# A change to a kernel

A Trainium2 kernel in raw Bass. Each change is traced through the code before it is run; then its result is given, and at the end why.

## The inputs

From the reference program:

~~~python
D_MODEL = 1024
BATCH = 1
SEQ = 512
DEPTH = 2
N_MIXERS = 2
HEAD_DIM = 128
N_MAIN_HEADS = 12
N_MEM_HEADS = 4
N_MEM = 256
INNER = (N_MAIN_HEADS + N_MEM_HEADS) * HEAD_DIM
MAIN_W = N_MAIN_HEADS * HEAD_DIM
MEM_W = N_MEM_HEADS * HEAD_DIM
RET_KEY_DIM = HEAD_DIM // 2
BLOCK_Q = 128
RET_CHUNK = 128
ROPE_BASE = 10000.0
EPS = 1e-6
NEG = -1e30
FOX_IN = 3 * MAIN_W + N_MAIN_HEADS + MEM_W + INNER
RET_IN = 2 * N_MAIN_HEADS * RET_KEY_DIM + MAIN_W + MEM_W + INNER
N_FOX = len(range(0, DEPTH, N_MIXERS))
N_RET = len(range(1, DEPTH, N_MIXERS))
DEPTH_2 = 1
GRID_W = 64
CTX_LEN = 256
D_HYENA = 512
D_GLA = D_MODEL - D_HYENA
GLA_HEADS = 4
GLA_DK = D_GLA // 2
GLA_DV = D_GLA
GLA_HEAD_DK = GLA_DK // GLA_HEADS
GLA_HEAD_DV = GLA_DV // GLA_HEADS
GATE_RANK = 16
GATE_NORMALIZER = 16.0
GLA_CHUNK = 64
SHORT_CONV = 3
FILTER_EMB = 33
FILTER_BANDS = (FILTER_EMB - 1) // 2
FILTER_HIDDEN = 64
FAST_DECAY_PCT = 0.3
SLOW_DECAY_PCT = 1.5
DECAY_TARGET = 1e-2
D_FF = 4 * D_MODEL
def setup_inputs(seed=0):
    out = dict(first_inputs(seed))
    for name, value in second_inputs(seed + 1).items():
        if name != "x":
            out[name + "_2"] = value
    return out
def setup_inputs(seed=0):
    import zlib
    import numpy as np
    out = dict(_drawn_inputs(seed))
    spreads = {}
    factors = {'mem_norm_g': 8.0,
     'ctx_2': 3.322,
     'c_ctx_2': 4.573,
     'conv_b_2': 4.389,
     'gk_w_fwd_2': 3.048,
     'gk_b_fwd_2': 8.0,
     'gk_w_bwd_2': 4.036,
     'gk_b_bwd_2': 8.0,
     'gla_norm_2': 8.0,
     'norm_mlp_2': 3.795}
    for name, (base, spread) in spreads.items():
        noise = np.random.default_rng([zlib.crc32(name.encode()), seed]).standard_normal(out[name].shape)
        drawn = base * np.exp(spread * noise) if base else spread * noise
        out[name] = __import__('jax').numpy.asarray(drawn.astype(out[name].dtype))
    for name, factor in factors.items():
        out[name] = (out[name] * factor).astype(out[name].dtype)
    return out
~~~

## The kernel

This version passes the check below. Parts that the changes do not touch are left out, as marked.

~~~python
import math
from contextlib import ExitStack
import numpy as np
import concourse.bass as bass
from concourse import mybir
ALU = mybir.AluOpType
ACT = mybir.ActivationFunctionType
AX = mybir.AxisListType
F32 = mybir.dt.float32
F32R = mybir.dt.float32r
BF16 = mybir.dt.bfloat16
U32 = mybir.dt.uint32
KB = 1024
BASE = 16640
NRAW, NW = 5, 3
T = 512
MAGIC = 12582912.0
TWO_PI_HI = 6.28125
TWO_PI_LO = 2.0 * math.pi - 6.28125
PI_BELOW = 3.1415925
PAR = {}
_at = 0
# ... lines 23 to 27 left out
NPAR = _at
class Count:
    def __init__(self, sem):
        self.sem, self.n = sem, 0
class Line:
    def __init__(self, count):
        self.count, self.work, self.seen = count, [], {}
    def wait(self, *marks):
        for c, v in marks:
            if self.seen.get(c, 0) < v:
                self.seen[c] = v
                self.work.append((None, c.sem, v))
    def quiet(self, f, *a, after=(), **k):
        self.wait(*after)
        self.work.append((f, a, k, None, 0))
    def do(self, f, *a, after=(), **k):
        self.wait(*after)
        self.count.n += 1
        self.work.append((f, a, k, self.count.sem, 1))
        return (self.count, self.count.n)
    def dma(self, f, dst, src, count, after=()):
        self.wait(*after)
        count.n += 16
        self.work.append((f, (dst, src), {}, count.sem, 16))
        return (count, count.n)
    def replay(self, eng):
        for w in self.work:
            if w[0] is None:
                eng.wait_ge(w[1], w[2])
            else:
                i = w[0](*w[1], **w[2])
                if w[3] is not None:
                    i.then_inc(w[3], w[4])
# ... lines 61 to 63 left out
    def __init__(self, ap):
        self.ap, self.free = ap, ()
def weight_plan():
    plan = []
    def pair(w, k0, k1, cols):
        for k in range(k0, k1, 4):
            plan.append(("w", w, k, cols))
    def ada(i):
        plan.append(("ada", i // 8, i % 8, None))
# ... lines 73 to 106 left out
    def up(g):
        for n in range(4):
            pair("up", 0, 8, (1024 * g + 256 * n,))
    def down(g):
        for n in range(4):
            pair("down", 8 * g, 8 * g + 8, (256 * n,))
# ... lines 113 to 118 left out
def program(nc, a, out):
    with ExitStack() as stack:
        build(nc, a, out, stack)
def build(nc, a, out, stack):
    V, S, G, PE, SP = nc.vector, nc.scalar, nc.gpsimd, nc.tensor, nc.sync
    sems = []
    def count(name):
        c = Count(stack.enter_context(nc.semaphore(name)))
        sems.append(c)
        return c
    def at(name, shape, kb, dt=F32, extra=0):
        return nc.alloc_sbuf_tensor_at(name, shape, dt, offset=BASE + int(kb * KB) + extra)
    pe, dve, act, pool, sp = (Line(count("s_" + n)) for n in ("pe", "dve", "act", "pool", "sp"))
    s_raw = [count("s_raw%d" % i) for i in range(NRAW)]
    s_x, s_par = count("s_x"), count("s_par")
    s_mem = [count("s_mem%d" % i) for i in range(2)]
    s_sw = [count("s_sw%d" % i) for i in range(4)]
    s_d = [count("s_d%d" % i) for i in range(2)]
    s_c = [count("s_c%d" % i) for i in range(12)]
    s_out = count("s_out")
    psum = stack.enter_context(nc.psum_tensor("banks", [128, 8, 512], F32))
    raw = at("raw", [128, NRAW, 1024], 0)
    wh = at("wh", [128, NW, 1024], 20, F32R)
    wl = at("wl", [128, NW, 1024], 32, F32R)
    X = at("X", [128, 8, T], 44)
    HH = at("HH", [128, 8, T], 60, F32R)
    HL = at("HL", [128, 8, T], 76, F32R)
    OH = at("OH", [128, 16, T], 92, F32R)
    OL = at("OL", [128, 16, T], 124, F32R)
# ... lines 148 to 162 left out
    def P(name, i=0, n=1):
        o = PAR[name][0] + i
        return par[:, o:o + n]
    def copy(dst, src, after=()):
        return act.do(S.activation, dst, src, ACT.Copy, after=after)
    def copy_scaled(dst, src, scale, after=()):
        return act.do(S.activation, dst, src, ACT.Copy, scale=scale, after=after)
    def afn(dst, src, f, after=(), **k):
        return act.do(S.activation, dst, src, f, after=after, **k)
    def tt(dst, x, y, op, after=()):
        return dve.do(V.tensor_tensor, dst, x, y, op, after=after)
    def ts(dst, x, s1, s2, op0, op1=None, after=()):
        if op1 is None:
            return dve.do(V.tensor_scalar, dst, x, s1, None, op0, after=after)
        return dve.do(V.tensor_scalar, dst, x, s1, s2, op0, op1, after=after)
    def stt(dst, x, s, y, op0, op1, after=()):
        return dve.do(V.scalar_tensor_tensor, out=dst, in0=x, scalar=s, in1=y, op0=op0, op1=op1, after=after)
    def vcopy(dst, src, after=()):
        return dve.do(V.tensor_copy, dst, src, after=after)
    def mm(dst, w, x, start, stop, after=(), mark=False):
        f = pe.do if mark else pe.quiet
        return f(PE.matmul, dst, w, x, start=start, stop=stop, skip_group_check=True, after=after)
    def tr(dst, x, after=(), mark=False):
        f = pe.do if mark else pe.quiet
        return f(PE.transpose, dst, x, ident[:, :], after=after)
    bank = [Bank(psum[:, i, :]) for i in range(8)]
    lot = [0]
    def halves(t, h_dst, l_dst, after, bias=None):
        if bias is None:
            m = copy(h_dst, t, after=after)
            lot[0] += 1
            if lot[0] % 3:
                return pool.do(G.tensor_tensor, l_dst, t, h_dst.bitcast(F32), ALU.subtract, after=[m, *after])
            return tt(l_dst, t, h_dst.bitcast(F32), ALU.subtract, after=[m, *after])
        m = afn(h_dst, t, ACT.Identity, bias=bias, after=after)
        return stt(l_dst, t, bias, h_dst.bitcast(F32), ALU.add, ALU.subtract, after=[m, *after])
# ... lines 199 to 207 left out
    def load_raw():
        i = st["raw"]
        if i >= len(plan):
            return
        st["raw"] += 1
        s = i % NRAW
        landed[i] = sp.dma(SP.dma_start, raw[:, s, :], a["wst"][i], s_raw[s], after=raw_free[s])
    def ada_reduce(which, dst, bias):
        def go():
            m = ada_mark[which]
            b = [bank[6], bank[7]]
            for h in range(2):
                for j in range(4):
                    k = tr(b[h].ap[:, 128 * j:128 * j + 128], ada_acc[which][:, 512 * h + 128 * j:512 * h + 128 * j + 128],
                           after=[m, *b[h].free], mark=(j == 3))
                r = dve.do(V.tensor_reduce, dst[:, 4 * h:4 * h + 4],
                           b[h].ap.rearrange("p (j q) -> p j q", j=4), AX.X, ALU.add, after=[k])
                b[h].free = [r]
            ada_free[which] = [k]
            ada_done.append(tt(dst, dst, bias, ALU.add, after=[r]))
# ... lines 228 to 246 left out
    def split_next():
# ... lines 248 to 260 left out
        m1 = copy(wh[:, q, :], raw[:, s, :], after=[m, *w_free[q]])
        m2 = pool.do(G.tensor_tensor, wl[:, q, :], raw[:, s, :], wh[:, q, :].bitcast(F32), ALU.subtract, after=[m1])
        raw_free[s] = [m2]
        ready[u] = m2
        load_raw()
        return True
    def take():
        u = st["take"]
        st["take"] += 1
        while st["nsplit"] <= u + 2 and split_next():
            pass
        while later and later[0][0] <= u:
            later.pop(0)[1]()
        return u % NW, ready[u]
    def release(q, m):
        w_free[q] = [m]
    def features(xh, xl, kts, n, first, last, after, banks, slot=None):
# ... lines 278 to 293 left out
    def tokens(xh, xl, nt_tok, kh, after, banks, slot=None):
# ... lines 295 to 309 left out
    def unit_f(xh, xl, n=T, after=(), banks=None):
        banks = banks or bank[0:2]
        for kh in range(2):
            features(xh, xl, range(4 * kh, 4 * kh + 4), n, kh == 0, kh == 1, after, banks)
    def unit_t(xh, xl, n=4, after=(), banks=None):
        banks = banks or bank[0:2]
        for kh in range(2):
            q, m, e = tokens(xh, xl, n, kh, after, banks)
            release(q, e)
    def take_128():
        q, m = take()
        w = [wh[:, q, :].rearrange("p (k n) -> p k n", k=8), wl[:, q, :].rearrange("p (k n) -> p k n", k=8)]
        return q, m, w
    def slot_128(q, m, w, xh, xl, n, after, b):
        for k in range(8):
            mm(b.ap[:, 0:n], w[0][:, k, :], xh[:, k, 0:n], k == 0, False, after=[m, after[k] if after else m, *b.free])
            mm(b.ap[:, 0:n], w[0][:, k, :], xl[:, k, 0:n], False, False)
            e = mm(b.ap[:, 0:n], w[1][:, k, :], xh[:, k, 0:n], False, k == 7, mark=(k == 7))
        b.done = e
        return e
    C0 = 167.5
    T1, T2 = at("T1", [128, T], C0 + 30), at("T2", [128, T], C0 + 32)
    R = at("R", [128, T], C0 + 38)
    ACC = at("ACC", [128, T], C0 + 24)
    one = eps[:, 1:2]
    M = {}
    tfree = [[], []]
    turn = [0]
    def temp():
        turn[0] += 1
        i = turn[0] % 2
        return i, (T1, T2)[i], tfree[i]
    def add_square(t, n, first, after):
        i, q, tf = temp()
        m = afn(q[:, 0:n], t, ACT.Square, after=[*after, *tf])
        if first:
            m = vcopy(ACC[:, 0:n], q[:, 0:n], after=[m, *M.get("acc free", [])])
        else:
            m = tt(ACC[:, 0:n], ACC[:, 0:n], q[:, 0:n], ALU.add, after=[m, M["acc"]])
        tfree[i] = [m]
        M["acc"] = m
    def rstd(src, after, n, dim, dst, dst_free, b):
        e = mm(b.ap[:, 0:n], ones[:, :], src, True, True, after=[*after, *b.free, M["cst"]], mark=True)
        m = afn(dst, b.ap[:, 0:n], ACT.Ln, after=[e, M["eps"], *dst_free], scale=1.0 / dim, bias=eps[:, 0:1])
        b.free = [m]
        return e, afn(dst, dst, ACT.Exp, after=[m], scale=-0.5)
    def acc_rstd(n, free=()):
        e, m = rstd(ACC[:, 0:n], [M["acc"]], n, 1024, R[:, 0:n], [*M.get("R free", []), *free], bank[6])
        M["acc free"] = [e]
        return m
    def normed(src, g, rm, n, xh, xl, after, bias=None, ks=range(8)):
        ms = []
        for k in ks:
            i, t, tf = temp()
            m = stt(t[:, 0:n], src[:, k, 0:n], g(k), R[:, 0:n], ALU.mult, ALU.mult, after=[rm, *tf, *after])
            h = halves(t[:, 0:n], xh[:, k, 0:n], xl[:, k, 0:n], [m, *after], None if bias is None else bias(k))
            tfree[i] = [h]
            ms.append(h)
        if ms:
            M["R free"] = [m]
        return Tiles(ms)
    MX = at("MX", [128, 8, 256], 148)
    MH, ML = at("MH", [128, 8, 256], 124, F32R), at("ML", [128, 8, 256], 132, F32R)
    maskf = at("maskf", [128, 128], 183.5)
    RM = at("RM", [128, 256], C0 + 8)
# ... lines 375 to 385 left out
    for _ in range(NRAW - 3):
        load_raw()
    m = dve.do(V.memset, eps[:, 0:1], 1e-6)
    M["eps"] = dve.do(V.memset, one, 1.0)
    mem_h = Tiles()
    for k in range(8):
# ... lines 392 to 399 left out
    def mem_rstd():
        e, m = rstd(ACC[:, 0:256], [M["acc"]], 256, 1024, RM[:, :], [], bank[6])
        for t in range(2):
            e = mm(bank[7].ap[:, t:t + 1], ACC[:, 128 * t:128 * t + 128], ones[:, 0:1], t == 0, t == 1,
                   after=[*bank[7].free], mark=(t == 1))
        m2 = afn(rcol[:, 0:2], bank[7].ap[:, 0:2], ACT.Ln, after=[e], scale=1.0 / 1024, bias=eps[:, 0:1])
        bank[7].free = [m2]
        M["acc free"] = [e]
        return m, afn(rcol[:, 0:2], rcol[:, 0:2], ACT.Exp, after=[m2], scale=-0.5)
# ... lines 409 to 440 left out
    OFF = {0: 0, 1: T, 3: 896, 2: 1024}
    BK = {0: 2, 1: 3, 3: 3, 2: 4}
# ... lines 443 to 445 left out
    CB, CT = at("CB", [128, T], C0 + 26), at("CT", [128, T], C0 + 28)
    QSCALE = 1.0 / math.sqrt(128.0)
    mx, nmx, sm, rs = small["mx"], small["nmx"], small["sum"], small["rs"]
    def region(j):
        o = 0 if j != 3 else 384
        return bank[BK[j]], bank[BK[j]].ap[:, o:o + T - 128 * j]
    def gate_in(j, after, dst):
        i, t, tf = temp()
        m = afn(t[:, :], bank[j].ap, ACT.Tanh, after=[bank[j].done, *tf], scale=0.5)
        m = stt(dst, t[:, :], 1.0, bank[j].ap, ALU.add, ALU.mult, after=[m, *after])
        tfree[i] = [m]
        bank[j].free = [m]
        return m
    def store_v(after):
        es = []
        for t in range(2):
            dst, src = Vt[:, 2 * t:2 * t + 2, :], bank[t].ap.rearrange("p (t n) -> p t n", t=2)
            f = copy if t == 0 else vcopy
            es.append(f(dst, src, after=[bank[t].done, *after]))
            bank[t].free = [es[-1]]
        M["v"] = es
    def attend(h, v, b):
        for j in range(4):
            o = OFF[j]
            n = T - 128 * j
            e = mm(b.ap[:, 128 * j:T], v(j), PT[:, o:o + n], j == 0, j == 3,
                   after=[M["pt", j], *M["v"], *b.free], mark=(j == 3))
        M["o", h] = M["pt read"] = e
        M["v read"] = e
    def finish(tile, gate, gm, e, b):
        i, t, tf = temp()
        m = stt(t[:, :], b.ap, 0.5, gate, ALU.mult, ALU.mult, after=[e, *gm, *tf])
        b.free = [m]
        h = halves(t[:, :], OH[:, tile, :], OL[:, tile, :], [m])
        tfree[i] = [h]
        M["oh", tile] = h
        M["z read"] = m
    def mem_scores(l, h):
        S4 = Sm.rearrange("p (i m) -> p i m", i=4)
        for i in range(4):
# ... lines 486 to 488 left out
            if i % 2:
                m = dve.do(V.tensor_reduce, mx[:, i - 1:i + 1], b.ap.rearrange("p (i m) -> p i m", i=2), AX.X, ALU.max,
                           after=[e, *M.get("mx free", [])])
        M["q read"] = e
# ... lines 493 to 499 left out
        M["nmx free"] = [x]
        m = dve.do(V.reciprocal, rs[:, 0:4], sm[:, 0:4], after=[x])
        M["sm free"] = [m]
        for i in range(4):
            m2 = ts(S4[:, i, :], S4[:, i, :], rs[:, i:i + 1], None, ALU.mult, after=[m])
        M["s"] = m2
    def mem_turn(h):
        S4 = Sm.rearrange("p (i m) -> p i m", i=4)
        for j in range(2):
            b = bank[(4, 7)[j]]
            for i in range(4):
                e = tr(b.ap[:, 128 * i:128 * i + 128], S4[:, i, 128 * j:128 * j + 128],
                       after=[M["s"], *b.free], mark=(i == 3))
            M["pt", j] = (copy, vcopy)[j](PT[:, T * j:T * j + T], b.ap, after=[e, *M.get("pt readers", [])])
            b.free = [M["pt", j]]
        M["s read"] = [e]
    def mem_attend(l, h):
        b = bank[5]
        for j in range(2):
            e = mm(b.ap, vm[l][:, j, 128 * h:128 * h + 128], PT[:, T * j:T * j + T], j == 0, j == 1,
                   after=[M["pt", j], *b.free], mark=(j == 1))
        M["pt readers"] = [e]
        finish(12 + h, Zt[:, h % 2, :], [M["z", h % 2]], e, b)
# ... lines 523 to 535 left out
    def store_q(j, scale, after):
        b = bank[j]
        M["q", j] = afn(Qt[:, j, :], b.ap, ACT.Copy, after=[b.done, *after], scale=scale)
        b.free = [M["q", j]]
# ... lines 540 to 572 left out
    cb_free = m
    m = dve.do(V.tensor_tensor_scan, CT[:, :], ones[:, 0:1].to_broadcast([128, T]), R[:, :], 0.0, ALU.mult, ALU.add,
               after=[m])
    M["R free"] = [m]
# ... lines 577 to 585 left out
    def fox_scores(h):
# ... lines 587 to 601 left out
        for i in (3, 2, 0, 1):
# ... lines 603 to 606 left out
            free[BK_Q[i]] = [m]
            mr = dve.do(V.tensor_reduce, mx[:, i:i + 1], s, AX.X, ALU.max, after=[m])
            mn = ts(nmx[:, i:i + 1], mx[:, i:i + 1], -1.0, None, ALU.mult, after=[mr, *M["nmx free"]])
            x = afn(s, s, ACT.Exp, bias=nmx[:, i:i + 1], accum_out=sm[:, i:i + 1], after=[mn, *M["sm free"]])
# ... lines 611 to 613 left out
        M["nmx free"] = [x]
        m = dve.do(V.reciprocal, rs[:, 0:4], sm[:, 0:4], after=[x])
        M["sm free"] = [m]
        for i in (3, 2, 0, 1):
# ... lines 618 to 620 left out
    BK_Q = {3: 2, 2: 3, 0: 3, 1: 4}
    OFF_Q = {3: 0, 2: 0, 0: 384, 1: 0}
    OFF_S = {3: 0, 2: T, 0: 896, 1: 1024}
# ... lines 624 to 637 left out
    def main_attend(h, b):
        attend(h, lambda j: Vt[:, j, 128 * (h % 2):128 * (h % 2) + 128], b)
        M["pt readers"] = [M["pt read"]]
    def fox_attend(h):
        main_attend(h, bank[5])
        finish(h, Zt[:, h % 2, :], [M["z", h % 2]], M["o", h], bank[5])
# ... lines 644 to 671 left out
    def next_h(g, bias=None, extra=()):
        rm = acc_rstd(T)
        return normed(X, g, rm, T, HH, HL, [M["x", 7], M["pe"], *extra], bias)
    M["pe"] = bank[1].done
    hs = next_h(lambda k: P("g1", k))
    QA, QB, KR = at("QA", [128, T], C0), at("QB", [128, T], C0 + 2), at("KR", [128, T], C0 + 4)
    QX, KX = at("QX", [128, T], C0 + 6), at("KX", [128, T], C0 + 16)
    QS, KS_ = at("QS", [128, T], C0 + 18), at("KSw", [128, T], C0 + 26)
    DT = [at("D%d" % i, [128, T], C0 + 34 + 2 * i) for i in range(2)]
    SQ = at("SQ", [128, T], C0 + 28)
    COS, SIN = at("COS", [128, T], 144), at("SIN", [128, T], 146)
# ... lines 683 to 686 left out
    def load_d(h):
        if h < 12:
            M["d"][h] = sp.dma(SP.dma_start, DT[h % 2][:, :], a["dec"][h], s_d[h % 2], after=d_free[h % 2])
    layer_mem(1, hs, [M["pe"]])
    for h in range(2):
        load_d(h)
    m = dve.do(V.memset, QA[64:128, :], 0.0, after=[M["pe"], M["acc free"][0]])
    M["zq"] = dve.do(V.memset, QB[0:64, :], 0.0)
    M["sk read"] = M["q read"]
    def rotate(p):
# ... lines 697 to 738 left out
    def ret_attend(h):
        b = bank[(5, 7)[h % 2]]
        main_attend(h, b)
        M["sq"] = afn(SQ[:, :], b.ap, ACT.Square, after=[M["o", h], *M.get("sq free", [M["pe"]])])
    def ret_norm(h):
        e, m = rstd(SQ[:, :], [M["sq"]], T, 128, R[:, :], M["R free"], bank[6])
        M["sq free"] = [e]
        m = tt(R[:, :], R[:, :], Zt[:, h % 2, :], ALU.mult, after=[m, M["z", h % 2]])
        finish(h, R[:, :], [m], m, bank[(5, 7)[h % 2]])
        M["R free"] = [M["z read"]]
# ... lines 749 to 767 left out
    UR, US = at("UR", [128, 4, T], C0), at("US", [128, 4, T], C0 + 8)
    FW = at("FW", [128, 3, 128], C0 + 18)
    FO, FH, EN = at("FO", [128, 1024], 156), at("FH", [128, T], 160), at("EN", [128, T], 162)
    FA, FZ, DEL = at("FA", [128, T], C0 + 26), at("FZ", [128, T], C0 + 34), at("DEL", [128, T], C0 + 36)
# ... lines 772 to 778 left out
    W = FZ
    def filter_layer(l):
        e = mm(bank[2].ap, FW[:, l, :], fs["src"][:, :], True, True, after=[fs["m"], *bank[2].free], mark=True)
        m = ts(FH[:, :], bank[2].ap, P("fb", l), P("fr"), ALU.add, ALU.mult, after=[e, *loads])
        bank[2].free = [m]
        m2 = ts(FA[:, :], FH[:, :], 0.5 / math.pi, MAGIC, ALU.mult, ALU.add, after=[m])
        m2 = ts(FA[:, :], FA[:, :], MAGIC, None, ALU.subtract, after=[m2])
        m = stt(FH[:, :], FA[:, :], -TWO_PI_HI, FH[:, :], ALU.mult, ALU.add, after=[m2])
        m = stt(FH[:, :], FA[:, :], -TWO_PI_LO, FH[:, :], ALU.mult, ALU.add, after=[m])
        m = ts(FH[:, :], FH[:, :], PI_BELOW, -PI_BELOW, ALU.min, ALU.max, after=[m])
        fs["m"] = afn(FH[:, :], FH[:, :], ACT.Sin, after=[m])
        fs["src"], fs["w"] = FH, [e]
    def filter_taps(t):
# ... lines 792 to 798 left out
        if t == 0:
            m1 = dve.do(V.memset, A1[0:1, :], 0.0, after=[m1])
        tt(UR[:, t, :], FA[:, :], A1[:, :], ALU.add, after=[m1, m0, M["v read"], M["z read"]])
        m = tt(US[:, t, :], FA[:, :], A1[:, :], ALU.subtract)
# ... lines 803 to 813 left out
    def filter_norm():
        for c in range(4):
            e = mm(bank[4].ap[:, c:c + 1], EN[:, 128 * c:128 * c + 128], ones[:, 0:1], c == 0, c == 3,
                   after=[M["en"], *bank[4].free], mark=(c == 3))
        m = afn(chs, bank[4].ap[:, 0:4], ACT.Ln, after=[e], bias=eps[:, 0:1])
        bank[4].free = [m]
        m = afn(chs, chs, ACT.Exp, after=[m], scale=-0.5)
        M["chs"] = ts(chs, chs, 2.0 / 1024.0, None, ALU.mult, after=[m])
        fs["en"] = e
# ... lines 823 to 829 left out
    PEL = bank[1].done
    TC, TS = at("TC", [128, 4, T], 124), at("TS", [128, 4, T], 132)
    KRe, KSi = at("KRe", [128, 4, T], 140), at("KSi", [128, 4, T], 148)
    UT = at("UT", [128, 4, T], 156)
    UK = at("UK", [128, 4, T], C0 + 16)
    X1 = at("X1", [128, 2, T], C0 + 26)
    m_tc = sp.dma(SP.dma_start, TC[:, :, :], a["dft"][0], s_c[5], after=[PEL])
    m_ts = sp.dma(SP.dma_start, TS[:, :, :], a["dft"][1], s_c[10])
    rm = acc_rstd(T)
    for k in range(8):
        M["x", k] = stt(X[:, k, :], X[:, k, :], P("gf", k), R[:, :], ALU.mult, ALU.mult, after=[rm, M["x", 7]])
        add_square(X[:, k, :], T, k == 0, [M["x", k]])
    M["R free"] = [M["x", 7]]
    gx, gxc, gx2 = small["gx"], small["gxc"], small["gx2"]
    stt(gx[:, :], mod[:, 8:16], 1.0, P("gmix", 0, 8), ALU.add, ALU.mult, after=ada_done)
    stt(gx2[:, :], mod[:, 32:40], 1.0, P("gmlp", 0, 8), ALU.add, ALU.mult)
    M["gx"] = stt(gxc[:, :], modc[:, 8:16], 1.0, P("gmix", 0, 8), ALU.add, ALU.mult)
    def spectrum(f):
        for d, (tab, y, dst) in enumerate(((TC, UR, KRe), (TS, US, KSi))):
            b = bank[2 + (2 * f + d) % 4]
            for t in range(4):
                e = mm(b.ap, tab[:, t, 128 * f:128 * f + 128], y[:, t, :], t == 0, t == 3,
                       after=[(m_tc, m_ts)[d], m_hp[-1], *b.free], mark=(t == 3))
            m = (copy, vcopy)[d](dst[:, f, :], b.ap, after=[e, m_hp[-1], PEL])
            b.free = [m]
            M["k", f, d] = m
    spectrum(0)
    spectrum(1)
    rm = acc_rstd(T)
    x_h = normed(X, lambda k: gx[:, k:k + 1], rm, T, HH, HL, [PEL, M["gx"]], lambda k: mod[:, k:k + 1])
    spectrum(2)
    spectrum(3)
    for t in range(4):
        e = mm(bank[7].ap[0:1, :], TS[:, t, 0:1], UR[:, t, :], t == 0, t == 3, after=[*bank[7].free], mark=(t == 3))
    M["k", 0, 1] = vcopy(KSi[0:1, 0, :], bank[7].ap[0:1, :], after=[e, M["k", 0, 1]])
    bank[7].free = [M["k", 0, 1]]
    k_done = e
    def conv(j, c, dst, after):
        b3, d3 = (v.rearrange("p (r w) -> p r w", w=64) for v in (bank[j].ap, dst))
        m = afn(dst, bank[j].ap, ACT.Identity, after=[bank[j].done, *after], scale=P("cw", 12 + c), bias=P("cb", c))
        m = stt(d3[:, :, 1:64], b3[:, :, 0:63], P("cw", c), d3[:, :, 1:64], ALU.mult, ALU.add, after=[m])
        m = stt(d3[:, :, 0:63], b3[:, :, 1:64], P("cw", 24 + c), d3[:, :, 0:63], ALU.mult, ALU.add, after=[m])
        bank[j].free = [m]
        return m
    for half in range(2):
        unit_f(HH, HL, T, x_h)
        x1 = [conv(j, 4 + 2 * half + j, X1[:, j, :], [M["acc free"][0], m_hp[-1], k_done]) for j in range(2)]
        unit_f(HH, HL)
        for j in range(2):
            c = 2 * half + j
            i, t, tf = temp()
            m = conv(j, 8 + c, t[:, :], tf)
            m = tt(UT[:, c, :], t[:, :], X1[:, j, :], ALU.mult, after=[m, x1[j], en_read])
            tfree[i] = [m]
            b = bank[2 + c]
            for k in range(4):
                e = tr(b.ap[:, 128 * k:128 * k + 128], UT[:, c, 128 * k:128 * k + 128], after=[m, *b.free], mark=(k == 3))
            M["uk", c] = (copy, vcopy)[j](UK[:, :, 128 * c:128 * c + 128], b.ap.rearrange("p (k q) -> p k q", k=4),
                                          after=[e, k_done])
            b.free = [M["uk", c]]
    us = [M["uk", c] for c in range(4)]
    for f in range(4):
        bs = []
        for d, tab in enumerate((TC, TS)):
            b = bank[2 + (2 * f + d) % 4]
            for t in range(4):
                e = mm(b.ap, tab[:, t, 128 * f:128 * f + 128], UK[:, t, :], t == 0, t == 3,
                       after=[*us, *b.free], mark=(t == 3))
            bs.append((b, e))
        (b0, e0), (b1, e1) = bs
        ks = [M["k", f, 0], M["k", f, 1], k_done]
        m = tt(UR[:, f, :], b0.ap, KRe[:, f, :], ALU.mult, after=[e0, *ks])
        i, t, tf = temp()
        m2 = tt(t[:, :], b0.ap, KSi[:, f, :], ALU.mult, after=[e0, *tf])
        m3 = tt(US[:, f, :], b1.ap, KSi[:, f, :], ALU.mult, after=[e1])
        i2, t2, tf2 = temp()
        m4 = tt(t2[:, :], b1.ap, KRe[:, f, :], ALU.mult, after=[e1, *tf2])
        b0.free, b1.free = [m2], [m4]
        m = pool.do(G.tensor_tensor, KRe[:, f, :], UR[:, f, :], US[:, f, :], ALU.subtract, after=[m4])
        m = pool.do(G.tensor_tensor, KSi[:, f, :], t[:, :], t2[:, :], ALU.add)
        tfree[i] = tfree[i2] = [m]
        if f == 0:
            ts(KRe[0:1, 0, :], UR[0:1, 0, :], 0.5, None, ALU.mult, after=[m])
            y0 = ts(KSi[0:1, 0, :], US[0:1, 0, :], 0.5, None, ALU.mult)
        M["y", f] = m
    m = dve.do(V.memset, TS[:, :, 0:1], 0.0, after=[e1])
    m_nyq = sp.dma(SP.dma_start, TS[0:1, 0, :], a["nyq"], s_c[6], after=[m])
    x0 = []
    for half in range(2):
        unit_f(HH, HL)
        for j in range(2):
            x0.append(conv(j, 2 * half + j, UK[:, 2 * half + j, :], [e1]))
    YH, YL = at("YH", [128, 8, T], 92, F32R), at("YL", [128, 8, T], 108, F32R)
    for c in range(4):
        b = bank[2 + c]
        for d, (y, tab) in enumerate(((KRe, TC), (KSi, TS))):
            for f in range(4):
                e = mm(b.ap, y[:, f, 128 * c:128 * c + 128], tab[:, f, :], d == 0 and f == 0, d == 1 and f == 3,
                       after=[M["y", f], y0, m_nyq, m, *b.free], mark=(f == 3))
        i, t, tf = temp()
        m1 = afn(t[:, :], b.ap, ACT.Copy, after=[e, M["chs"], *tf], scale=chs[:, c:c + 1])
        b.free = [m1]
        m1 = stt(t[:, :], UT[:, c, :], P("hb", c), t[:, :], ALU.mult, ALU.add, after=[m1])
        m1 = tt(t[:, :], t[:, :], UK[:, c, :], ALU.mult, after=[m1, *x0])
        tfree[i] = [halves(t[:, :], YH[:, c, :], YL[:, c, :], [m1])]
        M["yh", c] = tfree[i][0]
    inv_done, x0_read = e, m1
    CX = at("CX", [128, 8, 256], 140)
    CH, CL = at("CH", [128, 8, 256], 124, F32R), at("CL", [128, 8, 256], 132, F32R)
    m_cx = sp.dma(SP.dma_start, CX[:, :, :], a["ctxT"], s_c[7], after=[inv_done])
    qT, kT = at("qT", [128, 2, T], 140), at("kT", [128, 2, T], 144)
    KK, VV = at("KK", [128, 4, 256], 148), at("VV", [128, 4, T], 152)
    GR, GW = at("GR", [128, T], 160), at("GW", [128, 2, 256], 162)
    OG, LG = at("OG", [128, 4, T], C0), at("LG", [128, 2, 4, 256], C0 + 8)
    KC, VC = at("KC", [128, 2, 256], C0 + 16), at("VC", [128, 2, T], C0 + 18)
    LC, GC = at("LC", [128, 2, 2, 256], C0 + 22), at("GC", [128, 256], C0 + 26)
    MS = at("MS", [128, 6, 128], C0 + 34)
    unit_f(HH, HL)
    for j in range(2):
        M["og", j] = gate_in(j, [M["y", 3], y0], OG[:, j, :])
    for k in range(8):
        add_square(CX[:, k, :], 256, k == 0, [m_cx, x0_read])
    rm = acc_rstd(256)
    c_h = normed(CX, lambda k: gxc[:, k:k + 1], rm, 256, CH, CL, [inv_done, M["gx"]], lambda k: modc[:, k:k + 1])
    cx_read = M["R free"][0]
    wide = [x0_read, cx_read, M["acc free"][0]]
    m_gw = sp.dma(SP.dma_start, GW[:, :, :], a["gkw"], s_c[8], after=wide)
    m_ms = sp.dma(SP.dma_start, MS[:, :, :], a["masks"], s_c[9])
    unit_f(HH, HL)
    for j in range(2):
        m = act.do(S.activation, qT[:, j, :], bank[j].ap, ACT.Copy, scale=0.125, after=[bank[j].done, cx_read])
        bank[j].free = [m]
        M["qT", j] = m
    q, m, w = take_128()
    slot_128(q, m, w, HH, HL, T, (), bank[0])
    e = slot_128(q, m, w, CH, CL, 256, c_h, bank[1])
    release(q, e)
    m = copy(GR[:, :], bank[0].ap, after=[bank[0].done, *wide])
    bank[0].free = [m]
    g1 = dve.do(V.memset, GR[32:33, :], 1.0, after=[m])
    m = copy(GC[:, :], bank[1].ap[:, 0:256], after=[e])
    bank[1].free = [m]
    g2 = dve.do(V.memset, GC[32:33, :], 1.0, after=[m])
    def log_gates(b, src, t0, d, dst, ready):
        for t in range(2):
            e = mm(b.ap[:, 256 * t:256 * t + 256], src[:, 128 * (t0 + t):128 * (t0 + t) + 128], GW[:, d, :], t == 0, t == 1,
                   after=[ready, m_gw, *b.free], mark=(t == 1))
        i, t, tf = temp()
        m = afn(t[:, :], b.ap, ACT.Abs, after=[e, *tf])
        m = afn(t[:, :], t[:, :], ACT.Exp, after=[m], scale=-1.0)
        m = afn(t[:, :], t[:, :], ACT.Ln, after=[m], bias=one)
        m = stt(dst, b.ap, 0.0, t[:, :], ALU.min, ALU.subtract, after=[m, *wide])
        tfree[i] = [m]
        b.free = [m]
        return m
    for d in range(2):
        for t0 in (0, 2):
            M["lg"] = log_gates(bank[2 + t0 // 2], GR, t0, d, LG[:, d, t0:t0 + 2, :].rearrange("p t n -> p (t n)"), g1)
        M["lg"] = log_gates(bank[7], GC, 0, d, LC[:, d, :, :].rearrange("p t n -> p (t n)"), g2)
    def both(kh, fm, b_ctx):
        q, m = take()
        if fm:
            features(HH, HL, range(4 * kh, 4 * kh + 4), T, kh == 0, kh == 1, (), bank[0:2], (q, m))
        else:
            tokens(HH, HL, 4, kh, (), bank[0:2], (q, m))
        _, _, e = tokens(CH, CL, 2, kh, c_h, [b_ctx], (q, m))
        release(q, e)
    both(0, True, bank[4])
    both(1, True, bank[4])
    for j in range(2):
        M["kT", j] = (copy, vcopy)[j](kT[:, j, :], bank[j].ap, after=[bank[j].done, cx_read])
        bank[j].free = [M["kT", j]]
    M["kc"] = copy(KC[:, :, :], bank[4].ap.rearrange("p (t n) -> p t n", t=2), after=[bank[4].done, *wide])
    bank[4].free = [M["kc"]]
    for half in range(2):
        both(0, False, bank[4])
        both(1, False, bank[4])
        cols = slice(256 * half, 256 * half + 256)
        for j in range(2):
            M["vv", half, j] = (copy, vcopy)[j](VV[:, 2 * j:2 * j + 2, cols], bank[j].ap.rearrange("p (t n) -> p t n", t=2),
                                                after=[bank[j].done, *wide])
            bank[j].free = [M["vv", half, j]]
        M["vc", half] = copy(VC[:, :, cols], bank[4].ap.rearrange("p (t n) -> p t n", t=2), after=[bank[4].done, *wide])
        bank[4].free = [M["vc", half]]
        if half == 0:
            for j in range(2):
                b = bank[5 + j]
                for k in range(4):
                    e = tr(b.ap[:, 128 * k:128 * k + 128], kT[:, j, 128 * k:128 * k + 128],
                           after=[M["kT", j], *b.free], mark=(k == 3))
                M["kk", j] = (copy, vcopy)[j](KK[:, :, 128 * j:128 * j + 128], b.ap.rearrange("p (k q) -> p k q", k=4),
                                              after=[e, *wide])
                b.free = [M["kk", j]]
    vs = [M["vv", h, j] for h in range(2) for j in range(2)]
    unit_f(HH, HL)
    for j in range(2):
        M["og", 2 + j] = gate_in(j, wide, OG[:, 2 + j, :])
    h_dead = bank[1].done
    QG = [[at("QG%d%d" % (d, h), [128, T], 60 + 4 * d + 2 * h) for h in range(2)] for d in range(2)]
    KI = [at("KI%d" % d, [128, T], 68 + 2 * d) for d in range(2)]
    KE = [[at("KE%d%d" % (d, h), [128, 4, 128], 72 + 4 * d + 2 * h) for h in range(2)] for d in range(2)]
    EP = [at("EP%d" % d, [128, T], 80 + 2 * d) for d in range(2)]
    AT = [at("AT%d" % d, [128, T], 84 + 2 * d) for d in range(2)]
    KEC = at("KEC", [128, 2, 128], 88)
    EM = [at("EM%d" % n, [128, T], o) for n, o in enumerate((89, 160, 162))]
    em_free, em_turn = [[h_dead], [M["lg"]], [M["lg"]]], [0]
    SS = [at("SS%d" % d, [128, 8, 256], 124 + 8 * d) for d in range(2)]
    for d in range(2):
        dve.do(V.memset, QG[d][0][64:128, :], 0.0, after=[h_dead])
        dve.do(V.memset, QG[d][1][0:64, :], 0.0)
        dve.do(V.memset, KE[d][0][64:128, :, :], 0.0)
        dve.do(V.memset, KE[d][1][0:64, :, :], 0.0)
        zd = dve.do(V.memset, AT[d][:, :], 0.0)
    at_free = [[zd], [zd]]
    core_free = [zd, h_dead]
    s_free = [h_dead]
    def em():
        em_turn[0] += 1
        n = em_turn[0] % 3
        return n, EM[n], em_free[n]
    def gla_decays(i, d):
        hc = slice(128 * i, 128 * i + 128)
        b = bank[2 + d]
        for t in range(4):
            e = mm(b.ap[:, 128 * t:128 * t + 128], LG[:, d, t, hc], MS[:, d, :], t == 0, t == 3,
                   after=[M["lg"], m_ms, *b.free], mark=(t == 3))
        m1 = afn(EP[d][:, :], b.ap, ACT.Exp, after=[e, *core_free], scale=0.0625)
        n, x, xf = em()
        m2 = afn(x[:, :], b.ap, ACT.Exp, after=[e, *xf], scale=-0.0625)
        b.free = [m2]
        tt(QG[d][0][0:64, :], qT[0:64, i, :], EP[d][0:64, :], ALU.mult, after=[m1, M["qT", i], *core_free])
        tt(QG[d][1][64:128, :], qT[64:128, i, :], EP[d][64:128, :], ALU.mult)
        M["qk", d] = tt(KI[d][:, :], kT[:, i, :], x[:, :], ALU.mult, after=[m2, M["kT", i]])
        em_free[n] = [M["qk", d]]
        M["ep", d] = m1
    def gla_ends(i, d):
        hc = slice(128 * i, 128 * i + 128)
        b = bank[6 + d]
        for t in range(4):
            e = mm(b.ap[:, 128 * t:128 * t + 128], MS[:, 2 + d, :], LG[:, d, t, hc], t == 0, t == 3,
                   after=[M["lg"], m_ms, *b.free], mark=(t == 3))
        n, x, xf = em()
        m2 = afn(x[:, :], b.ap, ACT.Exp, after=[e, *xf], scale=0.0625)
        b.free = [m2]
        e3 = x[:, :].rearrange("p (t n) -> p t n", t=4)
        tt(KE[d][0][0:64, :, :], KK[0:64, :, hc], e3[0:64], ALU.mult, after=[m2, M["kk", i], *core_free])
        M["ke", d] = tt(KE[d][1][64:128, :, :], KK[64:128, :, hc], e3[64:128], ALU.mult)
        em_free[n] = [M["ke", d]]
    def gla_context(i, d):
        hc, vcol = slice(128 * i, 128 * i + 128), slice(256 * i, 256 * i + 256)
        b = bank[(4, 5)[d]]
        o = b.ap
        seq = ((0, 4, 0), (0, None, 1), (1, 4, 1)) if d == 0 else ((0, 5, 0), (1, 5, 1), (1, None, 0))
        for n, (t, mk, s) in enumerate(seq):
            e = mm(o[:, 128 * t:128 * t + 128], MS[:, mk, :] if mk else ones[:, :], LC[:, d, s, hc], n == 0, n == 2,
                   after=[M["lg"], m_ms, *b.free], mark=(n == 2))
        n, x, xf = em()
        m2 = afn(x[:, 0:256], o[:, 0:256], ACT.Exp, after=[e, *xf], scale=0.0625)
        m = tt(KEC[:, :, :], KC[:, :, hc], x[:, 0:256].rearrange("p (t n) -> p t n", t=2), ALU.mult,
               after=[m2, M["kc"], *M.get("kec free", [h_dead])])
        em_free[n] = [m]
        for t in range(2):
            e = mm(o[:, 256:512], KEC[:, t, :], VC[:, t, vcol], t == 0, t == 1,
                   after=[m, M["vc", i], m2], mark=(t == 1))
        M["kec free"] = [e]
        M["ss", d] = vcopy(SS[d][:, 0, :], o[:, 256:512], after=[e, *s_free])
        b.free = [M["ss", d]]
    def gla_step(i, d, n):
        c = n if d == 0 else 7 - n
        b = bank[6 + d]
        e = mm(b.ap[:, 0:256], KE[d][c % 2][:, c // 2, :], VV[:, c // 2, 256 * i:256 * i + 256], True, True,
               after=[M["ke", d], *vs, *b.free], mark=True)
        last = 64 * c + (63 if d == 0 else 0)
        M["ss", d] = stt(SS[d][:, n + 1, :], SS[d][:, n, :], EP[d][:, last:last + 1], b.ap[:, 0:256],
                         ALU.mult, ALU.add, after=[e, M["ss", d], M["ep", d]])
        b.free = [M["ss", d]]
    def gla_scores(h):
        for d in range(2):
            b = bank[2 + d]
            for t in range(4):
                c = slice(128 * t, 128 * t + 128)
                e = mm(b.ap[:, c], KI[d][:, c], QG[d][h][:, c], t == 0, t == 3,
                       after=[M["qk", d], *b.free], mark=(t == 3))
            mask = MS[:, d:d + 1, :].bitcast(U32).to_broadcast([128, 4, 128])
            m = dve.do(V.copy_predicated, AT[d][:, :].rearrange("p (t n) -> p t n", t=4), mask,
                       b.ap.rearrange("p (t n) -> p t n", t=4), after=[e, *at_free[d]])
            b.free = [m]
            M["at", d] = m
    def gla_output(i, h):
        head = 2 * i + h
        b = bank[(4, 5)[h]]
        for d in range(2):
            for t in range(4):
                c = slice(128 * t, 128 * t + 128)
                e = mm(b.ap[:, c], VV[:, t, 128 * head:128 * head + 128], AT[d][:, c], d == 0 and t == 0, False,
                       after=[M["at", d], *vs, *b.free], mark=(t == 3))
            at_free[d] = [e]
        for d in range(2):
            for n in range(8):
                c = n if d == 0 else 7 - n
                e = mm(b.ap[:, 64 * c:64 * c + 64], SS[d][:, n, 128 * h:128 * h + 128], QG[d][h][:, 64 * c:64 * c + 64],
                       False, d == 1 and n == 7, after=[M["ss", d]], mark=(d == 1 and n == 7))
        it, t, tf = temp()
        M["gsq"] = (it, t, e, afn(t[:, :], b.ap, ACT.Square, after=[e, *tf]))
        return e
    def gla_norm(i, h):
        head = 2 * i + h
        b = bank[(4, 5)[h]]
        it, t, e, m = M["gsq"]
        e2, m = rstd(t[:, :], [m], T, 128, R[:, :], M["R free"], bank[6 + h])
        m = stt(R[:, :], R[:, :], P("gn"), OG[:, head, :], ALU.mult, ALU.mult, after=[m, M["og", head]])
        tfree[it] = [e2]
        it, t, tf = temp()
        m = stt(t[:, :], b.ap, 0.5, R[:, :], ALU.mult, ALU.mult, after=[m, *tf])
        b.free = [m]
        M["R free"] = [m]
        M["yh", 4 + head] = halves(t[:, :], YH[:, 4 + head, :], YL[:, 4 + head, :], [m])
        tfree[it] = [M["yh", 4 + head]]
    for i in range(2):
        for d in range(2):
            gla_ends(i, d)
        if i:
            gla_norm(0, 1)
        for d in range(2):
            gla_context(i, d)
        for d in range(2):
            gla_decays(i, d)
        for n in range(7):
            for d in range(2):
                gla_step(i, d, n)
            if n == 2:
                gla_scores(0)
        e = gla_output(i, 0)
        gla_scores(1)
        gla_norm(i, 0)
        e = gla_output(i, 1)
        core_free = s_free = [e]
    gla_norm(1, 1)
    for n in range(4):
        for kh in range(2):
            features(YH, YL, range(4 * kh, 4 * kh + 4), T, kh == 0, kh == 1,
                     [M["yh", k] for k in range(4 * kh, 4 * kh + 4)], bank[0:2])
        for j in range(2):
            t = 2 * n + j
            m = stt(X[:, t, :], bank[j].ap, mod[:, 16 + t:17 + t], X[:, t, :], ALU.mult, ALU.add, after=[bank[j].done])
            bank[j].free = [m]
            M["x", t] = m
            add_square(X[:, t, :], T, t == 0, [m, *(M["acc free"] if t == 0 else ())])
    y_dead = bank[1].done
    rm = acc_rstd(T)
    x_h = normed(X, lambda k: gx2[:, k:k + 1], rm, T, HH, HL, [M["x", 7], y_dead], lambda k: mod[:, 24 + k:25 + k])
    FHI = [at("FHI%d" % g, [128, 8, T], 92 + 32 * g, F32R) for g in range(2)]
    FLO = [at("FLO%d" % g, [128, 8, T], 108 + 32 * g, F32R) for g in range(2)]
    f_free = [[y_dead], [y_dead]]
    def up(g):
        for n in range(4):
            unit_f(HH, HL, T, x_h)
            for j in range(2):
                i, t, tf = temp()
                m = afn(t[:, :], bank[j].ap, ACT.Relu, after=[bank[j].done, *tf])
                bank[j].free = [m]
                m = tt(t[:, :], t[:, :], t[:, :], ALU.mult, after=[m])
                k = 2 * n + j
                M["f", g, k] = halves(t[:, :], FHI[g % 2][:, k, :], FLO[g % 2][:, k, :], [m, *f_free[g % 2]])
                tfree[i] = [M["f", g, k]]
    def down(g):
        for n in range(4):
            for kh in range(2):
                features(FHI[g % 2], FLO[g % 2], range(4 * kh, 4 * kh + 4), T, kh == 0, kh == 1,
                         [M["f", g, k] for k in range(4 * kh, 4 * kh + 4)], bank[0:2])
            for j in range(2):
                t = 2 * n + j
                m = stt(X[:, t, :], bank[j].ap, mod[:, 40 + t:41 + t], X[:, t, :], ALU.mult, ALU.add,
                        after=[bank[j].done, M["x", t]])
                bank[j].free = [m]
                M["x", t] = m
                if g == 3:
                    add_square(X[:, t, :], T, t == 0, [m, *(M["acc free"] if t == 0 else ())])
        f_free[g % 2] = [bank[1].done]
    up(0)
    for g in range(1, 4):
        up(g)
        down(g - 1)
    down(3)
    rm = acc_rstd(T)
    for k in range(8):
        m = stt(X[:, k, :], X[:, k, :], P("gfin", k), R[:, :], ALU.mult, ALU.mult, after=[rm, M["x", 7]])
        stored = sp.dma(SP.dma_start, out[:, k, :], X[:, k, :], s_out, after=[m])
    sp.wait(stored)
    with nc.Block() as block:
        @block.tensor
        def _(eng):
            pe.replay(eng)
        @block.vector
        def _(eng):
            dve.replay(eng)
        @block.scalar
        def _(eng):
            act.replay(eng)
        @block.gpsimd
        def _(eng):
            pool.replay(eng)
        @block.sync
        def _(eng):
            sp.replay(eng)
def constants():
    i = np.arange(128)
    ident = np.eye(128, dtype=np.float32)
    mask = np.where(i[None, :] <= i[:, None], 0.0, -1e30).astype(np.float32)
    h = np.arange(12, dtype=np.float64)
    lg = np.log1p(-np.exp2(-5.0 - h))
    lag = np.arange(T)[None, :] - i[:, None]
    dec = np.where(lag[None] >= 0, np.exp(lg[:, None, None] * np.maximum(lag, 0)[None]), 0.0).astype(np.float32)
# ... lines 1243 to 1263 left out
    fz = np.concatenate([z, np.tile(delta[None], (128, 1))], 1)
    same = (i[:, None] // 64) == (i[None, :] // 64)
# ... lines 1266 to 1270 left out
    def feats(v, w=None):
        v = v.reshape(-1)
        w = w or v.size // 128
        o = np.zeros((128 * w,), v.dtype)
        o[:v.size] = v
        return o.reshape(w, 128).T
    f32 = np.float32
    par = np.zeros((128, NPAR), f32)
    def put(name, v):
        o, w = PAR[name]
        par[:v.shape[0], o:o + v.shape[1]] = v
# ... lines 1282 to 1309 left out
    def turned(v):
        return np.ascontiguousarray(v[0].T.reshape(8, 128, -1).transpose(1, 0, 2))
# ... lines 1312 to 1324 left out
def kernel(**inputs):
    import concourse.bacc as bacc
    from concourse.bass_utils import run_bass_kernel_spmd
    nc = bacc.Bacc("TRN2", target_bir_lowering=False, num_devices=1)
    arrays = layout(inputs)
    aps = {k: nc.dram_tensor(k + "_dram", v.shape, mybir.dt.from_np(v.dtype), kind="ExternalInput").ap()
           for k, v in arrays.items()}
    out = nc.dram_tensor("out_dram", (128, 8, T), F32, kind="ExternalOutput").ap()
    program(nc, aps, out)
    r = run_bass_kernel_spmd(nc, [{k + "_dram": v for k, v in arrays.items()}], core_ids=[0])
    y = r.results[0]["out_dram"]
    return np.ascontiguousarray(y.transpose(2, 1, 0).reshape(1, T, 1024))
~~~

## The check

Each version is built for the chip and then run in the instruction-level simulator with its race detector on. The run must end, and the outputs must be finite and agree with the reference within bounds. A version can fail by a data race, a semaphore race, a deadlock, NaN or inf, wrong values, a read of memory that it has not written, or a refusal by the build. The simulator fills memory that was never written with NaN and refuses most reads of bytes that still belong to an earlier tile.

## Change 1, to the kernel above

~~~diff
--- before.py
+++ after.py
@@ -1034,12 +1034,10 @@
     EM = [at("EM%d" % n, [128, T], o) for n, o in enumerate((89, 160, 162))]
     em_free, em_turn = [[h_dead], [M["lg"]], [M["lg"]]], [0]
     SS = [at("SS%d" % d, [128, 8, 256], 124 + 8 * d) for d in range(2)]
+    zd = (pool.count, pool.count.n)
     for d in range(2):
-        dve.do(V.memset, QG[d][0][64:128, :], 0.0, after=[h_dead])
-        dve.do(V.memset, QG[d][1][0:64, :], 0.0)
-        dve.do(V.memset, KE[d][0][64:128, :, :], 0.0)
-        dve.do(V.memset, KE[d][1][0:64, :, :], 0.0)
-        zd = dve.do(V.memset, AT[d][:, :], 0.0)
+        for x in (KE[d][0][64:128, :, :], KE[d][1][0:64, :, :], QG[d][0][64:128, :], QG[d][1][0:64, :], AT[d][:, :]):
+            zd = pool.do(G.memset, x, 0.0, after=[h_dead, zd])
     at_free = [[zd], [zd]]
     core_free = [zd, h_dead]
     s_free = [h_dead]
~~~

### Trace

1. One hunk. Ten zero-fills (for d = 0, 1: `KE[d][0][64:128]`, `KE[d][1][0:64]`, `QG[d][0][64:128]`, `QG[d][1][0:64]`, `AT[d]`) move from `dve` to `pool`. Each carries `after=[h_dead, zd]`. `zd` starts as `(pool.count, pool.count.n)` and ends as a mark on `s_pool` instead of `s_dve`. It feeds `at_free` and `core_free`. No PSUM bank or allocation changes.

2. Legality. All ten operands are fp32 SBUF tensors made by `at`, starting at partition 0 or 64, with 64 or 128 partitions. The Trainium skill (GPSIMD Engine Reference) lists `memset` among the engine's operations and bars only PSUM. No operand here is in PSUM.

3. The chain on `s_pool`. Let N be `pool.count.n` at the hunk. The first memset waits `s_pool >= N` and `h_dead`, then raises the count to N+1. The second waits N+1. The sixth (d = 1, `KE[1][0]`) waits N+5, and the tenth (`AT[1]`) waits N+9 and yields `zd` = N+10. Can the chain hang? Every wait names an increment issued earlier on the same queue. `h_dead = bank[1].done` belongs to the preceding `unit_f(HH, HL)`, whose weight splits were queued on `pool` before these memsets. No cycle forms. Each increment waits for its predecessor, so N+10 means all ten fills have completed.

4. Earlier users of the bytes. In KB: QG at 60, 62, 64, 66; KE at 72, 74, 76, 78; AT at 84, 86. `HH` covers 60–76 and `HL` 76–92. Their writers are `halves` in `x_h = normed(X, ...)`, and the first `unit_f(HH, HL, T, x_h)` waited on those marks. Their readers are the matmuls, the last group ending at `h_dead`. `features`, which sets `.done`, is left out. The pool-side reads `h_dst.bitcast(F32)` are covered by the wait on N. The DVE-side reads of HH are the `x_h` marks themselves, which precede `h_dead` through PE. Each memset waits on `h_dead`, and that closes the write-after-read.

5. Removed waits. The first old memset made `dve` wait on `h_dead`. Which DVE writes into 60–92 relied on it? In `gla_ends(0, 0)`: `tt(KE[d][0][0:64...], after=[m2, M["kk", i], *core_free])` with `core_free = [zd, h_dead]`. This is the first DVE instruction after the hunk, so every later DVE instruction, including the unguarded `tt(KE[d][1][64:128...])`, is issued behind both waits. KEC at 88 carries `M.get("kec free", [h_dead])`. On ACT, `EP` waits `*core_free` and `EM[0]` at 89 waits `em_free[0] = [h_dead]`. Nothing is lost.

6. PE reads of the zeroed KE halves. `gla_step(0, 0, 0)`: c = 0, lhsT `KE[0][0][:, 0, :]`, all 128 partitions, `after=[M["ke", d], ...]`. Does PE see the pool fill of 64:128? `M["ke", 0]` is a DVE mark issued after the wait on N+10, so pool to DVE to PE orders it. For d = 1, n = 0: c = 7, `KE[1][1][:, 3, :]` waits `M["ke", 1]`, later on the same queue. At n = 6, c = 6 and c = 1, the marks are the same. The halves DVE writes are disjoint in partitions from the pool halves.

7. PE reads of QG. `gla_scores(0)` reads `QG[d][0][:, c]` after `M["qk", d]`. `gla_output` reads `QG[d][h]` after `M["ss", d]`. Both are DVE marks behind the wait in step 5, and `gla_decays` repeats `*core_free` on its first `tt`. The zero halves are in place by then.

8. AT. `copy_predicated` writes only the masked elements of `AT[d]`, `after=[e, *at_free[d]]`, with `at_free = [[zd], [zd]]`. Both entries hold N+10, which covers `AT[0]` (N+5) and `AT[1]` (N+10). PE reads after `M["at", d]`. The unmasked elements are therefore the written zeros and not stale HL data.

9. Trip i = 1 and neighbours. `core_free = s_free = [e]` as before, and the fills are not repeated. The later `normed` into HH and HL waits `y_dead`, a PE mark downstream of `zd`. The next pool instruction is the `halves` subtract in `gla_norm`, which waits on its ACT copy `m`, itself downstream of `zd`. The previous pool work (weight splits) is waited through N. The Trainium skill (SBUF — State Buffer) states that the port pair shared by DVE and GpSimd only blocks one party, which costs time and not data.

10. Weighing. No fault was found in operands, counts or ordering. The riskiest new access is PE's read of pool-zeroed KE and QG halves with no direct wait on `s_pool`. It is closed by `*core_free` on the first `tt` of `gla_ends`, which precedes every mark PE waits on. The version should pass.

Verdict before the run: it passes the check (chance of passing: 90 in 100).

### Result

The version passed the check.

## Why change 1 passed

A near version failed with a data race:

~~~text
RaceCondition: Serialization hazard (Pool instruction with Q7 core 4 writing SBUF partitions 64-79 then Pool instruction with Q7 core 0 writing SBUF partitions 64-79): the earlier instruction is Pool instruction #224 and engine Pool is only synchronized with Pool instructions through #222 when the current instruction issues; two Q7 cores both reading, or both writing, the same 16 SBUF partitions at the same time can corrupt data and hang the Pool engine (seen on trn2 hardware). Make the Pool engine wait for the earlier instruction's completion before it issues the current one.
Earlier instruction:
[cut]
~~~

From that version to this one:

~~~diff
--- before.py
+++ after.py
@@ -1035,10 +1035,8 @@
     em_free, em_turn = [[h_dead], [M["lg"]], [M["lg"]]], [0]
     SS = [at("SS%d" % d, [128, 8, 256], 124 + 8 * d) for d in range(2)]
+    zd = (pool.count, pool.count.n)
     for d in range(2):
-        pool.do(G.memset, QG[d][0][64:128, :], 0.0, after=[h_dead])
-        pool.do(G.memset, QG[d][1][0:64, :], 0.0)
-        pool.do(G.memset, KE[d][0][64:128, :, :], 0.0)
-        pool.do(G.memset, KE[d][1][0:64, :, :], 0.0)
-        zd = pool.do(G.memset, AT[d][:, :], 0.0)
+        for x in (KE[d][0][64:128, :, :], KE[d][1][0:64, :, :], QG[d][0][64:128, :], QG[d][1][0:64, :], AT[d][:, :]):
+            zd = pool.do(G.memset, x, 0.0, after=[h_dead, zd])
     at_free = [[zd], [zd]]
     core_free = [zd, h_dead]
~~~

The weak point is `pool` against itself. The fills start at different partitions: `[64:128]`, `[0:64]`, and `AT[d][:, :]` at 0. In a Pool compute instruction the Q7 cores are counted from the operand's start partition, so partitions 64-79 fall to core 0 in a `[64:128]` fill and to core 4 in a start-0, 128-partition instruction. The rule comes from the message: two cores both writing the same 16 partitions at once can corrupt data and hang the engine, so the later instruction must wait for the earlier one's completion, even on disjoint bytes.

In the near version only the `QG[d][0][64:128, :]` fills carried a wait, and that was `h_dead`, a PE mark. The message names core 4 on partitions 64-79 in #224, then core 0, with Pool synchronized only through #222. The later instruction is likely one of the `[64:128]` fills. The earlier is likely a 128-partition Pool write queued before the fills, such as the subtract in `split_next`; its text is cut.

Here `zd = (pool.count, pool.count.n)` makes the first fill wait for earlier Pool work, and `after=[h_dead, zd]` chains each fill to its predecessor. The original kernel had no such pair: the fills ran on `dve`. A chip run of either version: not run.

The trace in hindsight. The trace reached the outcome without naming the real risk: it never mapped Q7 cores to start partitions, and step 10 ranked PE's reads of KE and QG as riskiest. Step 3 decided it, showing the chain from N to N+10 that closes the Pool-on-Pool hazard; step 9 noted earlier Pool work is waited through N. Step 9 cleared the next Pool instruction without the core mapping; `core_free` puts it behind `zd`. Step 4 rested on the left-out `features` for `h_dead`, and step 3 on the left-out part of `split_next`; the pass settles both in the simulator only.

To carry over. When fills or copies move to GpSimd with operands of different start partitions, work out which Q7 core serves each 16-partition group in neighbouring Pool instructions, and check that each waits on the completion of the Pool work before it. That includes the first new instruction and the next old one, even when the bytes are disjoint.
